# A change to a kernel

A Trainium2 kernel in Tile. Each change is traced through the code before it is run; then its result is given, and at the end why.

## The inputs

From the reference program:

~~~python
D_MODEL = 1024
BATCH = 1
SEQ = 128
DEPTH = 2
DEC_BATCH = 1
DEC_SEQ = 1024
PAST_LEN = 128
GRID_W = 64
HEAD_DIM = 64
N_ATT_HEADS = 4
ATT_WIDTH = N_ATT_HEADS * 2 * HEAD_DIM
N_FOURIER_GROUPS = 4
FOURIER_GROUP_DIM = 64
FOURIER_WIDTH = N_FOURIER_GROUPS * FOURIER_GROUP_DIM
N_GMLP_HEADS = 4
GMLP_HEAD_DIM = 64
GMLP_WIDTH = N_GMLP_HEADS * GMLP_HEAD_DIM
CHUNK = 128
MIX_WIDTH = ATT_WIDTH + FOURIER_WIDTH + GMLP_WIDTH
IN_WIDTH = 4 * ATT_WIDTH + 2 * FOURIER_WIDTH + 3 * GMLP_WIDTH
ROPE_THETA = 10000.0
DEEPNORM_ALPHA = (2.0 * DEPTH) ** 0.25
DEEPNORM_BETA = (8.0 * DEPTH) ** -0.25
LN_EPS = 1e-5
RMS_EPS = 1e-5
BLOCK_Q = 128
kernel_name = 'hybrid_diffattn_fnet_gmlp_flow_step'
_drawn_inputs = setup_inputs
def setup_inputs(seed: int = 0) -> dict:
    key = jax.random.key(seed)
    ks = jax.random.split(key, 20)
    f32 = jnp.float32
    def nrm(k, shape, s):
        return jax.random.normal(k, shape, f32) * s
    return {
        'x_prompt': nrm(ks[0], (BATCH, SEQ, D_MODEL), 1.0),
        'x_sample': nrm(ks[1], (DEC_BATCH, DEC_SEQ, D_MODEL), 1.0),
        'c': nrm(ks[2], (DEC_BATCH, D_MODEL), 1.0),
        'cache_k': nrm(ks[3], (DEC_BATCH, DEPTH, N_ATT_HEADS, PAST_LEN, 2 * HEAD_DIM), 1.0),
        'cache_v': nrm(ks[4], (DEC_BATCH, DEPTH, N_ATT_HEADS, PAST_LEN, 2 * HEAD_DIM), 1.0),
        'c_ctx': nrm(ks[5], (D_MODEL,), 1.0),
        'w_ada': nrm(ks[6], (DEPTH, D_MODEL, 3 * D_MODEL), D_MODEL ** -0.5),
        'b_ada': nrm(ks[7], (DEPTH, 3 * D_MODEL), 0.02),
        'w_in': nrm(ks[8], (DEPTH, D_MODEL, IN_WIDTH), D_MODEL ** -0.5),
        'w_out': nrm(ks[9], (DEPTH, MIX_WIDTH, D_MODEL), DEEPNORM_BETA * MIX_WIDTH ** -0.5),
        'lam_q1': nrm(ks[10], (DEPTH, HEAD_DIM), 0.1),
        'lam_k1': nrm(ks[11], (DEPTH, HEAD_DIM), 0.1),
        'lam_q2': nrm(ks[12], (DEPTH, HEAD_DIM), 0.1),
        'lam_k2': nrm(ks[13], (DEPTH, HEAD_DIM), 0.1),
        'subln_w': 1.0 + nrm(ks[14], (DEPTH, 2 * HEAD_DIM), 0.02),
        'fourier_w': nrm(ks[15], (DEPTH, N_FOURIER_GROUPS, FOURIER_GROUP_DIM, FOURIER_GROUP_DIM), FOURIER_GROUP_DIM ** -0.5),
        'gmlp_ws': nrm(ks[16], (DEPTH, N_GMLP_HEADS, CHUNK, CHUNK), CHUNK ** -0.5),
        'gmlp_bs': nrm(ks[17], (DEPTH, N_GMLP_HEADS, CHUNK), 0.02),
        'ln_g': 1.0 + nrm(ks[18], (DEPTH, D_MODEL), 0.02),
        'ln_b': nrm(ks[19], (DEPTH, D_MODEL), 0.02),
    }
def setup_inputs(seed=0):
    import zlib
    import numpy as np
    out = dict(_drawn_inputs(seed))
    spreads = {}
    factors = {'cache_k': 6.319,
     'cache_v': 5.984,
     'lam_q1': 8.0,
     'lam_k1': 8.0,
     'lam_q2': 5.034,
     'lam_k2': 4.164,
     'subln_w': 8.0,
     'gmlp_bs': 8.0}
    for name, (base, spread) in spreads.items():
        noise = np.random.default_rng([zlib.crc32(name.encode()), seed]).standard_normal(out[name].shape)
        drawn = base * np.exp(spread * noise) if base else spread * noise
        out[name] = __import__('jax').numpy.asarray(drawn.astype(out[name].dtype))
    for name, factor in factors.items():
        out[name] = (out[name] * factor).astype(out[name].dtype)
    return out
~~~

## The kernel

This version passes the check below. Parts that the changes do not touch are left out, as marked.

~~~python
import math
from contextlib import ExitStack
import numpy as np
import concourse.bass as bass
import concourse.tile as tile
from concourse import mybir
from concourse._compat import with_exitstack
F32 = mybir.dt.float32
F32R = mybir.dt.float32r
AF = mybir.ActivationFunctionType
ALU = mybir.AluOpType
AX = mybir.AxisListType
D = 1024
L = 2
H = 4
SEQ_S = 1024
SEQ_P = 128
NT = 9
TOK = 1152
CH = 384
KT = 8
ALPHA = (2.0 * L) ** 0.25
LN_EPS = 1e-5
# ... lines 24 to 40 stand in the diff
    cp = ctx.enter_context(tc.tile_pool(name="cp", bufs=1))
    hp = ctx.enter_context(tc.tile_pool(name="hp", bufs=1))
    wp = ctx.enter_context(tc.tile_pool(name="wp", bufs=3))
    bp = ctx.enter_context(tc.tile_pool(name="bp", bufs=1))
    st = ctx.enter_context(tc.tile_pool(name="st", bufs=4))
    ps = ctx.enter_context(tc.tile_pool(name="ps", bufs=1, space=bass.MemoryType.PSUM))
    dr = ctx.enter_context(tc.tile_pool(name="dr", bufs=1, space=bass.MemoryType.DRAM))
    def psS(shape=(128, 3, 512), name="S"):
        return ps.tile(list(shape), F32, name=name, tag="S", bufs=2)
    def psM(shape=(128, 512), name="mm"):
        return ps.tile(list(shape), F32, name=name, tag="mm", bufs=2)
    def tW(shape, name="w", dt=F32R):
        return wp.tile(list(shape), dt, name=name, tag="W", bufs=3)
    def tX(shape, name="x", dt=F32):
        tag = X_TAGS.get(name, "X")
        return wp.tile(list(shape), dt, name=name, tag=tag, bufs=X_BUFS[tag])
    def tB(tag, shape, name, dt=F32R):
        return bp.tile(list(shape), dt, name=name, tag=tag, bufs=2)
    def tR(shape=(128, TOK), name="r", dt=F32):
        return bp.tile(list(shape), dt, name=name, tag="R", bufs=3)
    def tP(shape=(128, TOK), name="p", dt=F32):
        return bp.tile(list(shape), dt, name=name, tag="P", bufs=3)
    def tA(shape=(128, 2, NT, 256), name="a", dt=F32R):
        return bp.tile(list(shape), dt, name=name, tag="A", bufs=1)
    def small(shape, name, bufs=3, dt=F32):
        return st.tile(list(shape), dt, name=name, tag=name, bufs=bufs)
    cs = cp.tile([128, 256], F32, name="cs")
    sp.dma_start(cs, cst[:, 0:256])
    ident, onesm = cs[:, 0:128], cs[:, 128:256]
    rp = cp.tile([128, 2, SEQ_S], F32, name="rp")
    epsr = cp.tile([128, 1], F32, name="epsr")
    halfn = cp.tile([128, 1], F32, name="halfn")
    dve.memset(epsr, RMS_EPS)
    dve.memset(halfn, -0.5)
    sel2 = cp.tile([128, 2, 2], F32, name="sel2")
    dve.memset(sel2, 0.0)
# ... lines 77 to 82 stand in the diff
    mix_d = [dr.tile([128, NT, 6, 128], F32, name=f"mix_{l}") for l in range(L)]
# ... lines 84 to 111 stand in the diff
        return ba
    def mods_finish(l, part, acc, ba):
        for n in range(2):
            dve.tensor_tensor(ba[:, n * 512:(n + 1) * 512], acc[n], ba[:, n * 512:(n + 1) * 512], op=ALU.add)
        if part == 2:
            sp.dma_start(gate_d[l], ba)
            return
        pt = psM((128, KT, 2), "modt")
        for kt in range(KT):
            pe.transpose(pt[:, kt, :], ba[:, kt * 128:(kt + 1) * 128], ident[0:2, 0:2])
        if part == 1:
# ... lines 123 to 171 stand in the diff
        for i in range(2):
            dve.bn_stats(bs[:, i], src[:, i * 512:(i + 1) * 512])
        mv = small([128, 2], "mv")
        dve.bn_aggr(mv, bs)
        rs = small([128, 2], "rs")
        dve.tensor_scalar(rs[:, 0:1], mv[:, 1:2], LN_EPS, None, op0=ALU.add)
        pool.tensor_tensor(rs[:, 1:2], rs[:, 0:1], halfn, op=ALU.pow)
        return mv[:, 0:1], rs[:, 1:2]
    def normalize(dst, src, on_act=False):
        mu, rstd = norm_stats(src)
        if on_act:
            nb = small([128, 1], "nb")
            dve.scalar_tensor_tensor(nb, mu, -1.0, rstd, op0=ALU.mult, op1=ALU.mult)
            act.activation(dst, src, AF.Identity, bias=nb, scale=rstd)
# ... lines 186 to 194 stand in the diff
        for c in range(3):
            Hc[c] = hp.tile([128, 2, KT, CH], F32R, name=f"H{c}", tag=f"H{c}", bufs=1)
    def make_h(l, t, xn):
        cnd = 1 if t == 8 else 0
        c, o = t // 3, (t % 3) * 128
        for half in range(2):
            ks = slice(half * 4, half * 4 + 4)
            h32 = tX([128, 4, 128], "h32")
            pt = psS((128, 4, 128), "xt")
            for j in range(4):
                kt = half * 4 + j
                pe.transpose(pt[:, j, :], xn[:, kt * 128:(kt + 1) * 128], ident)
            for j in range(4):
                kt = half * 4 + j
                sc, sh = modT[l][:, 1, kt, cnd:cnd + 1], modT[l][:, 0, kt, cnd:cnd + 1]
                if half == 0 or l:
                    act.activation(h32[:, j], pt[:, j], AF.Identity, bias=sh, scale=sc)
                else:
                    dve.tensor_scalar(h32[:, j], pt[:, j], sc, sh, op0=ALU.mult, op1=ALU.add)
# ... lines 214 to 240 stand in the diff
        z = psM((128, len(ts), 256), "zt")
        for i, t in enumerate(ts):
# ... lines 243 to 253 stand in the diff
        act.activation(tmp, tmp, AF.Ln, bias=1.0)
        act.activation(tmp, tmp, AF.Exp, scale=-1.0)
        dve.tensor_tensor(dst, z, tmp, op=ALU.mult)
    def rotate(z, c, scale, dst, prompt):
        n = CH if c < 2 else 256
        zz = tX([128, CH], "zz")
        sh = tX([128, CH], "sh")
        act.activation(zz, z, AF.Copy, scale=scale)
        if c == 2:
            act.activation(prompt, zz[:, 256:384], AF.Copy)
        sl = slice(c * CH, c * CH + n)
# ... lines 265 to 275 left out
    class KUnit:
        def __init__(self, l, h):
            self.u = (l, U_K + h)
            self.l, self.h = l, h
        def begin(self):
            K = self.K = tB("K", [128, 2, TOK], "K")
            kp = self.kp = small([128, 128], "kp", 2)
            kc = tX([128, 128], "kc")
            sp.dma_start(kc, ckT[self.l, self.h])
            split_k(K, slice(SEQ_S, TOK), kc)
            res["k", self.l, self.h] = K, kp
        def chunk(self, c, z):
            r = rotate(z, c, 1.0, None, self.kp)
            split_k(self.K, slice(c * CH, c * CH + r.shape[1]), r)
            if c == 2:
                sp.dma_start(new_k[self.l, self.h], self.kp)
    class QUnit:
        def __init__(self, l, h):
            self.u = (l, U_Q + h)
            self.key = ("q", l, h)
        def begin(self):
            self.r, self.p = tR(name="qr"), small([128, 128], "qp", 2)
            res[self.key] = self.r, self.p
        def chunk(self, c, z):
            rotate(z, c, 0.125, self.r, self.p)
    class VUnit:
        def __init__(self, l, h):
            self.u = (l, U_V + h)
            self.l, self.h = l, h
        def begin(self):
            V = self.V = tB("V", [128, 2, NT, 128], "V")
            self.vp = small([128, 128], "vp", 2)
            vc = tX([128, 128], "vc")
            sp.dma_start(vc, cv[self.l, self.h])
            act.activation(V[:, 0, 8], vc, AF.Copy)
# ... lines 311 to 319 stand in the diff
            n = 3 if c < 2 else 2
            sl = slice(3 * c, 3 * c + n)
            act.activation(V[:, 0, sl], pt[:, :n], AF.Copy)
            if c == 2:
                act.activation(self.vp, pt[:, 2], AF.Copy)
                sp.dma_start(new_v[self.l, self.h], self.vp)
            dve.tensor_tensor(V[:, 1, sl], pt[:, :n], f(V[:, 0, sl]), op=ALU.subtract)
    class GUnit:
        def __init__(self, l, u, key):
            self.u = (l, u)
            self.key = key
        def begin(self):
            self.gs = res[self.key] = tR(name="gs")
        def chunk(self, c, z):
            silu_to(self.gs[:, c * CH:(c + 1) * CH], z, tX([128, CH], "gt"))
    finished = set()
# ... lines 336 to 360 stand in the diff
        def fill(self, ns):
            self.debt += ns
            while self.gens and self.debt > 0:
                try:
# ... lines 365 to 373 stand in the diff
            self.debt = 0.0
    def softmax_diff(l, p1, p2, zz, name):
# ... lines 376 to 385 stand in the diff
        act.activation(m, ms, AF.Identity, bias=epsr)
        act.activation(sq[:, :n], m, AF.Ln)
        act.activation(sq[:, :n], sq[:, :n], AF.Exp, scale=-0.5)
        pool.tensor_tensor(m, m, sq[:, :n], op=ALU.mult)
        pool.tensor_tensor(m, m, sq[:, :n], op=ALU.mult)
        pool.tensor_tensor(gs[:, sl], gs[:, sl], sq[:, :n], op=ALU.mult)
        dve.scalar_tensor_tensor(gs[:, sl], m, 3.0, gs[:, sl], op0=ALU.subtract, op1=ALU.mult)
    class Head:
# ... lines 394 to 398 left out
        def pack(self, p):
            qr, qs = self.qr, slice(p * 256, p * 256 + 256)
            Q = self.Q = tX([128, 3, 256], "Q", F32R)
# ... lines 402 to 404 left out
            act.activation(Q[0:64, 1], qr[64:128, qs], AF.Copy)
            pool.tensor_tensor(Q[0:64, 2], qr[0:64, qs], f(Q[0:64, 0]), op=ALU.subtract)
            pool.tensor_tensor(Q[64:128, 2], qr[64:128, qs], f(Q[64:128, 1]), op=ALU.subtract)
            return Q
        def score(self, Q, i, m, zz):
            S, K = psS(), self.K
            ql = slice((i % 2) * 128, (i % 2) * 128 + 128)
            r = slice(64 * m, 64 * m + 64)
# ... lines 413 to 418 stand in the diff
            dve.tensor_reduce(nm, S[:, :, :CH], axis=AX.XY, op=ALU.max, negate=True)
            P = tP(name="P")
            act.activation(P.rearrange("p (c k) -> p c k", c=3), S[:, :, :CH], AF.Exp, bias=nm,
                           accum_out=zz[:, m:m + 1])
            return P
        def transpose(self, i, a):
            if i % 2 == 0:
                self.A = tA()
            T = psS((128, 3, 4, 128), "T")
            ql = slice((i % 2) * 128, (i % 2) * 128 + 128)
            for kt in range(NT):
                pe.transpose(T[:, kt // 3, kt % 3, :], a[:, kt * 128:(kt + 1) * 128], ident)
            hi = self.A[:, 0, :, ql].rearrange("p (c k) q -> p c k q", c=3)
            lo = self.A[:, 1, :, ql].rearrange("p (c k) q -> p c k q", c=3)
            act.activation(hi, T[:, :, 0:3], AF.Copy)
            dve.tensor_tensor(lo, T[:, :, 0:3], f(hi), op=ALU.subtract)
        def values(self, p):
            pv = psS((128, 2, 256), "pv")
            for kt in range(NT):
# ... lines 438 to 472 stand in the diff
        done = None
        side = Stream()
        for n in range(8 * H + 2):
# ... lines 476 to 482 stand in the diff
                    Q = Qn
# ... lines 484 to 511 stand in the diff
                    th.transpose(ti, ta)
# ... lines 513 to 520 stand in the diff
                turn = hd, i, p1
    TG = [[0, 1], [2, 3], [4, 5], [6, 7], [8]]
    def local_u(l):
        ug = res["u", l] = tB("V", [128, NT, 256], "ug", F32)
        w = load_w256(l, U_U)
        for ts in TG:
            z = yield from mm_tok(w, ts)
            act.activation(ug[:, ts[0]:ts[-1] + 1], z, AF.Copy)
        w = load_w256(l, U_GM)
        for ts in TG:
            z = yield from mm_tok(w, ts)
            t = tX([128, 2, 256], "gmt")[:, :len(ts)]
            g = tX([128, 2, 256], "gmg")[:, :len(ts)]
            silu_to(g, z, t)
            sl = ug[:, ts[0]:ts[-1] + 1]
            pool.tensor_tensor(sl, sl, g, op=ALU.mult)
    def local_vm(l):
        vm = res["vm", l] = tB("K", [128, NT, 256], "vm", F32)
        w = load_w256(l, U_VM)
        for ts in TG:
# ... lines 541 to 553 left out
            for i in range(n):
                sl = v[:, i // H, (i % H) * 64:(i % H) * 64 + 64]
                dve.tensor_scalar(sl, sl, mv[:, i, 0:1], rs[:, i:i + 1], op0=ALU.subtract, op1=ALU.mult)
    def local_f(l):
        ff = [tX((128, 4, 256), "ff") for _ in range(2)]
        fp = small([128, 1, 256], "fp", 1)
        res["f", l] = ff, fp
        w = load_w256(l, U_F)
        for ts in TG:
            z = yield from mm_tok(w, ts)
            t = ts[0] % 4
            act.activation(fp if ts[0] == 8 else ff[ts[0] // 4][:, t:t + 2], z, AF.Copy)
# ... lines 566 to 595 left out
    def split(hi, lo, src, eng=None):
        act.activation(hi, src, AF.Copy)
        (eng or pool).tensor_tensor(lo, src, f(hi), op=ALU.subtract)
# ... lines 599 to 601 left out
        bd = tX([128, 2, 128], "bd")
        pool.memset(bd, 0.0)
        pw = psS((128, 2, 64), "pw")
        bds = tX([128, 2, 128], "bds")
# ... lines 606 to 611 left out
        bdr = tX([128, 2, 2, 128], "bdr", F32R)
# ... lines 613 to 615 left out
        for hf in range(2):
# ... lines 617 to 621 left out
    def local_fourier(l):
# ... lines 623 to 627 left out
        bdr, fo = [], []
# ... lines 629 to 640 left out
        dftp = tX((128, 256), "dftp")
        sp.dma_start(dftp, cst[:, 512:768])
        for j in range(2):
# ... lines 644 to 683 left out
            vs = tX((128, 2, 256), "vs")
# ... lines 685 to 691 left out
    def load_w_out(l):
        wo = {}
        def load(kt, hi, lo):
            raw = tX((128, D), "woraw")
# ... lines 696 to 698 left out
        for kt, tg in ((0, "V"), (1, "K")):
# ... lines 700 to 704 left out
        for i, kt in enumerate((2, 3, 6)):
# ... lines 706 to 708 left out
        t = tB("V", [128, 2, D], "wob")
        load(7, t[:, 0], t[:, 1])
        ta = tA((128, 4, D), "woa")
        for i, kt in enumerate((4, 5)):
            load(kt, ta[:, 2 * i], ta[:, 2 * i + 1])
        return wo
    MIX = (0, 1, 2, 3, 6, 7, 4, 5)
    def out_proj(l, wo):
# ... lines 717 to 729 stand in the diff
            sp.dma_start(x, x1_d[t] if l else (xp if t == 8 else xs[t * 128:(t + 1) * 128]))
            mx = tW((128, 2, KT, 128), "mx")
            split(mx[:, 0, 0:6], mx[:, 1, 0:6], mr, dve if t == 8 else pool)
            for j in range(2):
                split(mx[:, 0, 6 + j], mx[:, 1, 6 + j], F[j][:, t * 128:(t + 1) * 128])
            r = tX((128, D), "rr")
            for n in range(2):
                z = psM((128, 512), "y")
                ns = slice(n * 512, (n + 1) * 512)
                i = 0
                for k, kt in enumerate(MIX):
                    for a, b in PASSES:
                        pe.matmul(z, lhsT=mx[:, a, k, :], rhs=wo[kt][b][:, ns], start=i == 0, stop=i == 23)
# ... lines 743 to 750 stand in the diff
            if l + 1 < L:
                sp.dma_start(x1_d[t], r)
                normalize(x, r, on_act=True)
# ... lines 754 to 779 stand in the diff
        post = Stream(local_gmlp(l))
        fill.gens.append(Units([GUnit(l, U_GF + j, ("gf", l, j)) for j in range(2)]).gen(range(2)))
        fill.fill(1000)
        four = None
        while fill.gens:
            post.fill(700)
            fill.fill(1500)
        post.drain()
        four = Stream(local_fourier(l))
        four.drain()
# ... lines 790 to 795 left out
def _constants():
# ... lines 797 to 810 left out
    rope = np.zeros((128, 2, SEQ_S), np.float32)
# ... lines 812 to 815 left out
        rope[p, 0] = np.cos(ang)
        rope[p, 1] = np.sin(ang) * (1 if half else -1)
# ... lines 818 to 825 left out
    dft = dft.astype(np.float32)
    d = dft.reshape(2, 2, 2, 128, 512).transpose(0, 1, 3, 2, 4).reshape(2, 2, 128, 1024)
    return cst, rope, d
def kernel(**inputs):
    import concourse.bacc as bacc
    from concourse.bass_utils import run_bass_kernel_spmd
    a = {k: np.asarray(v) for k, v in inputs.items()}
    cst, rope, dft = _constants()
# ... lines 834 to 840 stand in the diff
        "w_out": a["w_out"],
# ... lines 842 to 848 stand in the diff
        "ln_g": a["ln_g"],
        "ln_b": a["ln_b"],
        "cst": cst,
        "rope": rope,
        "dft": dft,
    }
    outs = {"y_s": (SEQ_S, D), "y_p": (SEQ_P, D), "new_k": (L, H, 128, SEQ_P), "new_v": (L, H, SEQ_P, 128)}
    arrays = {f"in_{k}_dram": np.ascontiguousarray(v) for k, v in arrays.items()}
# ... lines 857 to 865 left out
~~~

## The check

Each version is built for the chip and then run in the instruction-level simulator with its race detector on. The run must end, and the outputs must be finite and agree with the reference within bounds. A version can fail by a data race, a semaphore race, a deadlock, NaN or inf, wrong values, a read of memory that it has not written, or a refusal by the build. The simulator fills memory that was never written with NaN and refuses most reads of bytes that still belong to an earlier tile. Tile gives a tile its slot at its first write; tiles of one tag take their slots in the order in which the code first writes them, while other ready work may be reordered; a deadlock over slots is found when the kernel is built. The race detector takes semaphore waits and drains, with what follows from them, as order. Queue order serves between TensorE's matmuls and transposes, except in the row-tile case below; on another engine it does not order a compute instruction's write after an earlier compute instruction's read, whatever the distance. It also counts as data races, when nothing orders them, two engines on one PSUM bank and 32-partition quadrant, reads included; two matmuls from different row tiles of one tiling mode into one bank and quadrant; and two Pool instructions in which different Q7 cores both read or both write the same 16 partitions, the cores being counted from each operand's start partition. A wait on an engine's compute instruction covers its earlier compute instructions. Most reads of SBUF or PSUM bytes last written under another tensor's name are refused, padding included.

## Change 1, to the kernel above

~~~diff
--- before.py
+++ after.py
@@ -24,17 +24,29 @@
 RMS_EPS = 1e-5
 LAM_INIT = [0.8 - 0.6 * math.exp(-0.3 * l) for l in range(L)]
 SWAP = [k ^ 16 for k in range(32)]
+PACE = 2
+SHARE = [1, 1, 1, 1]
 EARLY, LATE = 200, 0
-FILL = [1700, 1700, 1700, 3800]
+MODS_POOL = (1, 5)
+MHEAD = 2
+MFILL = 500
+START_X = (1, 1, 1, 1, 1, 1, 1, 2)
+START_W = (0, 0, 1, 2, 0, 0, 0, 0)
+H_POOL = ()
+AFF = 3
+NACT = ()
+NEARLY = 6
+SPLIT = ()
+FILL = [1500, 1500, 1700, 3000]
 U_Q, U_K, U_V, U_G, U_F, U_GF, U_U, U_VM, U_GM = 0, 4, 8, 12, 16, 18, 20, 22, 24
-X_TAGS = {"wr": ("wraw", "woraw", "wada", "tabr", "mr"), "z": ("zz", "sh", "gt", "vT", "h32", "gmt", "gmg", "fot", "vs", "bd", "pqp", "ws", "kc", "vc"), "Q": ("Q", "bdr", "wsr"),
-          "sq": ("sq", "wft", "dftp", "msq", "bds")}
+X_TAGS = {"wr": ("wraw", "woraw", "wada", "tabr", "mr", "ba"), "z": ("zz", "sh", "gt", "vT", "gmt", "gmg", "fot", "vs", "bd", "pqp", "ws", "kc", "vc", "Pp", "modacc"), "Q": ("Q", "bdr", "wsr", "h32"),
+          "sq": ("sq", "wft", "dftp", "msq", "bds", "cb", "cs4")}
 X_BUFS = {"wr": 2, "z": 3, "Q": 2, "sq": 3, "X": 2}
 X_TAGS = {n: t for t, names in X_TAGS.items() for n in names}
 def f(ap):
     return ap.bitcast(F32)
 @with_exitstack
-def backbone_step(ctx, tc, xs, xp, cT, w_ada, b_ada, w_in, w_out, ckT, cv, lamv, sub, wf, wsT, bsT,
+def backbone_step(ctx, tc, xs, xp, cT, w_ada, b_ada, w_in, w_out, ckT, cv, lamv, wf, wsT, bsT,
                   ln_g, ln_b, cst, rope, dft, y_s, y_p, new_k, new_v):
     nc = tc.nc
     pe, dve, act, pool, sp = nc.tensor, nc.vector, nc.scalar, nc.gpsimd, nc.sync
@@ -77,6 +89,8 @@
     for c in range(2):
         dve.memset(sel2[:, c, c:c + 1], 1.0)
     csil = cp.tile([128, KT, 2], F32, name="csil")
+    cs4 = tX([128, KT, 4], "cs4", F32R)
+    cb = tX([128, 34], "cb")
     modT = [cp.tile([128, 2, KT, 2], F32, name=f"modT{l}") for l in range(L)]
     gate_d = dr.tile([L, 2, D], F32, name="gate_d")
     x1_d = [dr.tile([128, D], F32, name=f"x1_{t}") for t in range(NT)]
@@ -84,28 +98,29 @@
     neglam = cp.tile([128, L], F32, name="neglam")
     subs = cp.tile([128, L], F32, name="subs")
     def silu_c():
-        c_in = tX([128, KT * 2], "zz")
-        sp.dma_start(c_in, cT)
+        sp.dma_start(cb, cT)
+        c_in = cb[:, 0:16]
         e = tX([128, KT * 2], "gt")
         t = act.activation(e, c_in, AF.Tanh, scale=0.5)
         with tc.issue_after(t.ins):
             act.preload_act_table_set("natural_log_exp_and_others")
         dve.tensor_scalar(e, e, 0.5, 0.5, op0=ALU.mult, op1=ALU.add)
-        dve.tensor_tensor(csil.rearrange("p k c -> p (k c)"), c_in, e, op=ALU.mult)
+        c2 = csil.rearrange("p k c -> p (k c)")
+        dve.tensor_tensor(c2, c_in, e, op=ALU.mult)
+        dve.tensor_copy(cs4[:, :, 0:2], csil)
+        dve.tensor_tensor(cs4[:, :, 2:4], csil, f(cs4[:, :, 0:2]), op=ALU.subtract)
     def small_consts():
-        lt = tX([128, 512], "lamt")
+        lt = tB("K", [128, 512], "lamt", F32)
         sp.dma_start(lt, lamv.partition_broadcast(128))
-        pr = tX([128, 256], "lamp")
+        pr = tB("V", [128, 256], "lamp", F32)
         dve.tensor_tensor(pr, lt[:, 0:256], lt[:, 256:512], op=ALU.mult)
         s = tX([128, 4], "gt")
         dve.tensor_reduce(s, pr.rearrange("p (a d) -> p a d", a=4), axis=AX.X, op=ALU.add)
         act.activation(s, s, AF.Exp)
-        sb = tX([128, L], "zz")
-        sp.dma_start(sb, sub)
         for l in range(L):
             dve.scalar_tensor_tensor(neglam[:, l:l + 1], s[:, L + l:L + l + 1], -LAM_INIT[l], s[:, l:l + 1],
                                      op0=ALU.add, op1=ALU.subtract)
-            dve.tensor_scalar(subs[:, l:l + 1], sb[:, l:l + 1], -0.5 * (1.0 - LAM_INIT[l]), None, op0=ALU.mult)
+            dve.tensor_scalar(subs[:, l:l + 1], cb[:, 32 + l:33 + l], -0.5 * (1.0 - LAM_INIT[l]), None, op0=ALU.mult)
     def mods_bias(l, part):
         ba = tX([2, D], "ba")
         sp.dma_start(ba, b_ada[l, part * D:(part + 1) * D].partition_broadcast(2))
@@ -123,49 +138,27 @@
             dve.tensor_scalar(modT[l][:, 1], pt, 1.0, None, op0=ALU.add)
         else:
             dve.tensor_copy(modT[l][:, 0], pt)
-    def mods_first():
-        ba = {part: mods_bias(0, part) for part in (1, 0)}
-        acc = {1: [psM((2, 512), "macc") for _ in range(2)]}
-        am = psS((2, 2, 512), "macc")
-        acc[0] = [am[:, 0], am[:, 1]]
-        x0 = []
-        for part, tags in ((1, "AVV"), (0, "KKWW")):
-            src, kt = {}, 0
-            for tg in tags:
-                n = 4 if tg == "A" else 2
-                t = (tA((128, n, D), "wa", F32) if tg == "A" else tW((128, n, D), "wa", F32) if tg == "W"
-                     else tB(tg, (128, n, D), "wa", F32))
-                for i in range(0, n, 2):
-                    k2 = kt + i
-                    sp.dma_start(t[:, i:i + 2], w_ada[0, k2 * 128:(k2 + 2) * 128, part * D:(part + 1) * D]
-                                 .rearrange("(k p) n -> p k n", p=128))
-                    src[k2], src[k2 + 1] = t[:, i], t[:, i + 1]
-                kt += n
-            for kt in range(KT):
-                for n in range(2):
-                    pe.matmul(acc[part][n], lhsT=csil[:, kt, :], rhs=src[kt][:, n * 512:(n + 1) * 512],
-                              start=kt == 0, stop=kt == KT - 1)
-            mods_finish(0, part, acc[part], ba[part])
-            if part == 1:
-                x0 = [load_x0(t) for t in range(3)]
-        return x0
     def mods(l, part):
         acc = [tX([128, D], "macc") for _ in range(2)]
         for kt in range(KT):
             w = tX([128, D], "wada")
             sp.dma_start(w, w_ada[l, kt * 128:(kt + 1) * 128, part * D:(part + 1) * D])
             for c in range(2):
-                with tc.high_priority(offset=-LATE):
-                    if kt == 0:
-                        dve.tensor_scalar(acc[c], w, csil[:, kt, c:c + 1], None, op0=ALU.mult)
-                    else:
-                        dve.scalar_tensor_tensor(acc[c], w, csil[:, kt, c:c + 1], acc[c], op0=ALU.mult, op1=ALU.add)
+                k = csil[:, kt, c:c + 1]
+                if kt == 0:
+                    dve.tensor_scalar(acc[c], w, k, None, op0=ALU.mult)
+                elif c == 1 and kt in MODS_POOL:
+                    act.activation(w, w, AF.Copy, scale=k)
+                    pool.tensor_tensor(acc[c], acc[c], w, op=ALU.add)
+                else:
+                    dve.scalar_tensor_tensor(acc[c], w, k, acc[c], op0=ALU.mult, op1=ALU.add)
             yield 1000
-        mres = psM((2, 512), "mres"), psM((2, 512), "mres")
+        ba = mods_bias(l, part)
+        mres = psS((2, 2, 512), "mres")
         for n in range(2):
             for c in range(2):
-                pe.matmul(mres[n], lhsT=sel2[:, c], rhs=acc[c][:, n * 512:(n + 1) * 512], start=c == 0, stop=c == 1)
-        mods_finish(l, part, mres, mods_bias(l, part))
+                pe.matmul(mres[:, n], lhsT=sel2[:, c], rhs=acc[c][:, n * 512:(n + 1) * 512], start=c == 0, stop=c == 1)
+        mods_finish(l, part, [mres[:, n] for n in range(2)], ba)
         yield 1000
     def norm_stats(src):
         bs = small([128, 2, 6], "bns")
@@ -186,9 +179,11 @@
         else:
             dve.tensor_scalar(dst, src, mu, rstd, op0=ALU.subtract, op1=ALU.mult)
     def load_x0(t):
-        xn = (tR if t % 2 else tP)((128, D), "x0")
+        if t in (5, 6, 8):
+            xn = tX((128, D), "x0") if t == 5 else tB("K" if t == 6 else "V", (128, D), "x0", F32)
+        else:
+            xn = (tR if t % 2 else tP)((128, D), "x0")
         sp.dma_start(xn, xp if t == 8 else xs[t * 128:(t + 1) * 128])
-        normalize(xn, xn)
         return xn
     Hc = {}
     def new_h():
@@ -214,27 +209,127 @@
             hi, lo = Hc[c][:, 0, ks, o:o + 128], Hc[c][:, 1, ks, o:o + 128]
             act.activation(hi, h32, AF.Copy)
             pool.tensor_tensor(lo, h32, f(hi), op=ALU.subtract)
-    def load_unit(l, u, hi, lo):
-        raw = tX([128, KT, 128], "wraw")
+    def make_h_pair(l, c, kp, xs3):
+        h32 = tX([128, 2, CH], "h32")
+        if c == 1 and kp % 2 == 0:
+            pts = [psM((128, CH), "xt") for _ in range(2)]
+        else:
+            pt = psS((128, 2, 512), "xt")
+            pts = [pt[:, 0, :CH], pt[:, 1, :CH]]
+        for j in range(2):
+            kt = 2 * kp + j
+            pt = pts[j]
+            for i, xn in enumerate(xs3):
+                pe.transpose(pt[:, i * 128:(i + 1) * 128], xn[:, kt * 128:(kt + 1) * 128], ident)
+            for cnd, sl in ((0, slice(0, 256 if c == 2 else CH)), (1, slice(256, CH))):
+                if cnd == 0 or c == 2:
+                    sc, sh = modT[l][:, 1, kt, cnd:cnd + 1], modT[l][:, 0, kt, cnd:cnd + 1]
+                    if j and c >= AFF:
+                        dve.tensor_scalar(h32[:, j, sl], pt[:, sl], sc, sh, op0=ALU.mult, op1=ALU.add)
+                    else:
+                        act.activation(h32[:, j, sl], pt[:, sl], AF.Identity, bias=sh, scale=sc)
+        ks = slice(2 * kp, 2 * kp + 2)
+        hi, lo = Hc[c][:, 0, ks], Hc[c][:, 1, ks]
+        act.activation(hi, h32, AF.Copy)
+        (pool if c * 4 + kp in H_POOL else dve).tensor_tensor(lo, h32, f(hi), op=ALU.subtract)
+    def start(proj):
+        raw = [hp.tile([128, 3, KT, 256], F32, name="wa", tag=f"H{c}", bufs=1) for c in (1, 2)]
+        raw.append(tA((128, 2, KT, 256), "wa", F32))
+        raw = [r[:, i] for r in raw for i in range(r.shape[1])]
+        xn = []
+        Hc[0] = hp.tile([128, 2, KT, CH], F32R, name="H0", tag="H0", bufs=1)
+        z = psS(name="z")
+        def project(q):
+            for kt in (2 * q, 2 * q + 1):
+                for i in range(3):
+                    for n, (a, b) in enumerate(((0, 0), (0, 1), (1, 0))):
+                        pe.matmul(z[:, i, :CH], lhsT=proj.w[i][:, a, kt, :], rhs=Hc[0][:, b, kt, :],
+                                  start=kt == 0 and n == 0, stop=kt == KT - 1 and n == 2)
+        for q in range(4):
+            cols = slice(q * 256, q * 256 + 256)
+            for part in (1, 0):
+                b = 2 * q + 1 - part
+                w = raw[b]
+                sp.dma_start(w, w_ada[0, :, part * D + q * 256:part * D + q * 256 + 256].rearrange("(k p) n -> p k n", p=128))
+                if b == 3:
+                    small_consts()
+                for _ in range(START_X[b]):
+                    xn.append(load_x0(len(xn)))
+                    if len(xn) <= NEARLY:
+                        normalize(xn[-1], xn[-1], on_act=len(xn) in NACT)
+                for _ in range(START_W[b]):
+                    proj.load_to(proj.loaded, "wraw2" if proj.loaded else "wraw")
+                n = 4 if b in SPLIT else 2
+                acc = psM((n, 256), "macc")
+                if b in SPLIT:
+                    for hf in range(2):
+                        hl = tB("KV"[hf], (128, 2, 4, 256), "was")
+                        split(hl[:, 0], hl[:, 1], w[:, 4 * hf:4 * hf + 4], dve)
+                        for e, m in ((0, 4), (1, 2)):
+                            for k in range(4):
+                                kt = 4 * hf + k
+                                pe.matmul(acc[0:m], lhsT=cs4[:, kt, 0:m], rhs=hl[:, e, k],
+                                          start=kt == e == 0, stop=e == 1 and kt == KT - 1)
+                else:
+                    for kt in range(KT):
+                        pe.matmul(acc, lhsT=csil[:, kt, :], rhs=w[:, kt], start=kt == 0, stop=kt == KT - 1)
+                sb = tX([n, 256], "modacc")
+                act.activation(sb, acc, AF.Copy)
+                pt = psM((128, 2, n), "modt")
+                for j in range(2):
+                    pe.transpose(pt[:, j], sb[:, j * 128:(j + 1) * 128], ident[0:n, 0:n])
+                m = modT[0][:, part, 2 * q:2 * q + 2]
+                bias = cb[:, 16 + part * KT + 2 * q:18 + part * KT + 2 * q].unsqueeze(2).to_broadcast([128, 2, 2])
+                dve.scalar_tensor_tensor(m, pt[:, :, 0:2], float(part), bias, op0=ALU.add, op1=ALU.add)
+                if n == 4:
+                    dve.tensor_tensor(m, m, pt[:, :, 2:4], op=ALU.add)
+            make_h_pair(0, 0, q, xn[:3])
+            if q:
+                project(q - 1)
+                proj.units[q - 1].begin()
+        project(3)
+        sp.dma_start(rp, rope)
+        for c in (1, 2):
+            Hc[c] = hp.tile([128, 2, KT, CH], F32R, name=f"H{c}", tag=f"H{c}", bufs=1)
+        late = []
+        for i in range(NEARLY, 6):
+            normalize(xn[i], xn[i], on_act=i + 1 in NACT)
+        for kp in range(4):
+            make_h_pair(0, 1, kp, xn[3:6])
+            if kp < 3:
+                late.append(proj.units[kp].chunk(0, z[:, kp, :CH]))
+        for g in late:
+            if g:
+                g()
+        for _ in proj.gen(range(0, 3), together=True, chunks=(1,)):
+            pass
+        for i in range(max(NEARLY, 6), 9):
+            normalize(xn[i], xn[i], on_act=i + 1 in NACT)
+        for kp in range(4):
+            make_h_pair(0, 2, kp, xn[6:9])
+    def load_unit(l, u, hi, lo, eng=pool, name="wraw"):
+        raw = tX([128, KT, 128], name)
         sp.dma_start(raw, w_in[l, u].rearrange("p (k m) -> p k m", k=KT))
         act.activation(hi, raw, AF.Copy)
-        pool.tensor_tensor(lo, raw, f(hi), op=ALU.subtract)
-    def load_w128(l, u):
+        eng.tensor_tensor(lo, raw, f(hi), op=ALU.subtract)
+    def load_w128(l, u, name="wraw"):
         w = tW([128, 2, KT, 128], "w128")
-        load_unit(l, u, w[:, 0], w[:, 1])
+        load_unit(l, u, w[:, 0], w[:, 1], name=name)
         return w
     def load_w256(l, u):
         whi, wlo = tW([128, KT, 256], "whi"), tW([128, KT, 256], "wlo")
         for j in range(2):
-            load_unit(l, u + j, whi[:, :, j * 128:(j + 1) * 128], wlo[:, :, j * 128:(j + 1) * 128])
+            load_unit(l, u + j, whi[:, :, j * 128:(j + 1) * 128], wlo[:, :, j * 128:(j + 1) * 128], dve if j else pool)
         return whi, wlo
-    def mm_dims(w, c):
+    def mm_dims(w, c, late=None):
         z = psM((128, CH), "z")
         n = 0
         for kt in range(KT):
             for a, b in ((0, 0), (0, 1), (1, 0)):
                 pe.matmul(z, lhsT=w[:, a, kt, :], rhs=Hc[c][:, b, kt, :], start=n == 0, stop=n == 23)
                 n += 1
+            if kt == 3 and late:
+                late()
             yield 486
         return z
     def mm_tok(w, ts):
@@ -243,11 +338,16 @@
             c, o = t // 3, (t % 3) * 128
             n = 0
             for kt in range(KT):
-                for a, b in ((0, 0), (0, 1), (1, 0)):
+                for a in range(2):
                     pe.matmul(z[:, i, :], lhsT=Hc[c][:, a, kt, o:o + 128],
-                              rhs=w[b][:, kt, :], start=n == 0, stop=n == 23)
+                              rhs=w[0][:, kt, :], start=n == 0, stop=False)
                     n += 1
-                yield 327
+                yield 218
+            for kt in range(KT):
+                pe.matmul(z[:, i, :], lhsT=Hc[c][:, 0, kt, o:o + 128],
+                          rhs=w[1][:, kt, :], start=False, stop=kt == KT - 1)
+                if kt % 2:
+                    yield 218
         return z
     def silu_to(dst, z, tmp):
         act.activation(tmp, z, AF.Exp, scale=-1.0)
@@ -311,9 +411,11 @@
             pool.tensor_tensor(V[:, 1, 8], vc, f(V[:, 0, 8]), op=ALU.subtract)
             res["v", self.l, self.h] = V, self.vp
         def chunk(self, c, z):
-            V = self.V
             vT = tX([128, CH], "vT")
             act.activation(vT, z, AF.Copy)
+            return lambda: self.turn(c, vT)
+        def turn(self, c, vT):
+            V = self.V
             pt = psM((128, 3, 128), "vt")
             for j in range(3):
                 pe.transpose(pt[:, j], vT[:, j * 128:(j + 1) * 128], ident)
@@ -336,25 +438,30 @@
     class Units:
         def __init__(self, units):
             self.units, self.w, self.loaded = units, {}, 0
-        def load_to(self, i):
+        def load_to(self, i, name="wraw"):
             while self.loaded <= min(i, len(self.units) - 1):
-                self.w[self.loaded] = load_w128(*self.units[self.loaded].u)
+                self.w[self.loaded] = load_w128(*self.units[self.loaded].u, name)
                 self.loaded += 1
-        def gen(self, which, together=False):
+        def gen(self, which, together=False, chunks=(0, 1, 2)):
+            late = None
             for g in ([which] if together else [[i] for i in which]):
                 self.load_to(g[-1])
-                for i in g:
-                    self.units[i].begin()
-                for c in range(3):
+                if chunks[0] == 0:
                     for i in g:
-                        z = yield from mm_dims(self.w[i], c)
-                        self.units[i].chunk(c, z)
-                        if c == 0 and i == g[0]:
+                        self.units[i].begin()
+                for c in chunks:
+                    for i in g:
+                        z = yield from mm_dims(self.w[i], c, late)
+                        with tc.high_priority(offset=LATE):
+                            late = self.units[i].chunk(c, z)
+                        if c == chunks[0] and i == g[0]:
                             self.load_to(g[-1] + 1)
                         yield 0
-                for i in g:
+                for i in g if chunks[-1] == 2 else ():
                     del self.w[i]
                     finished.add(self.units[i].u)
+            if late:
+                late()
     class Stream:
         def __init__(self, *gens):
             self.gens, self.debt = list(gens), 0.0
@@ -365,9 +472,11 @@
                     self.debt -= next(self.gens[0])
                 except StopIteration:
                     self.gens.pop(0)
+            if not self.gens:
+                self.debt = 0.0
         def until(self, *units):
             while self.gens and not finished.issuperset(units):
-                self.debt = min(self.debt, 0.0)
+                self.debt = 0.0
                 self.fill(1)
         def drain(self):
             self.fill(float("inf"))
@@ -376,10 +485,12 @@
         rz = small([128, 2], "rz")
         dve.reciprocal(rz, zz)
         pool.tensor_scalar(p2, p2, rz[:, 1:2], neglam[:, l:l + 1], op0=ALU.mult, op1=ALU.mult)
-        dve.scalar_tensor_tensor(p1, p1, rz[:, 0:1], p2, op0=ALU.mult, op1=ALU.add)
-    def finish_o(l, o, ms, n, gs, sl):
+        return dve.scalar_tensor_tensor(p1, p1, rz[:, 0:1], p2, op0=ALU.mult, op1=ALU.add)
+    def square_o(o, n):
         sq = tX([128, 256], "sq")
         act.activation(sq[:, :n], o, AF.Square)
+        return sq
+    def finish_o(l, o, ms, sq, n, gs, sl):
         pe.matmul(ms, lhsT=onesm, rhs=sq[:, :n], start=True, stop=True)
         dve.scalar_tensor_tensor(gs[:, sl], o, subs[:, l:l + 1], gs[:, sl], op0=ALU.mult, op1=ALU.mult)
         m = tX([128, 256], "msq")[:, :n]
@@ -413,6 +524,7 @@
             for n in range(3):
                 pe.matmul(S[:, n, :CH], lhsT=Q[:, m, ql], rhs=K[:, m, n * CH:(n + 1) * CH],
                           start=True, stop=False)
+            for n in range(3):
                 pe.matmul(S[:, n, :CH], lhsT=Q[r, 2, ql], rhs=K[r, m, n * CH:(n + 1) * CH],
                           start=False, stop=True)
             nm = small([128, 1], "nm", 4)
@@ -438,35 +550,34 @@
                 for e, (a, b) in enumerate(((0, 0), (0, 1), (1, 0))):
                     pe.matmul(pv[:, 0, :], lhsT=self.V[:, a, kt, :], rhs=self.A[:, b, kt, :],
                               start=kt == 0 and e == 0, stop=kt == 8 and e == 2)
-            finish_o(self.l, pv[:, 0, :], pv[:, 1, :], 256, self.gs, slice(p * 256, (p + 1) * 256))
+            sq = square_o(pv[:, 0], 256)
+            return lambda: finish_o(self.l, pv[:, 0], pv[:, 1], sq, 256, self.gs, slice(p * 256, (p + 1) * 256))
         def store(self):
             sp.dma_start(mix_d[self.l][:, :, self.h, :], self.gs.rearrange("p (t k) -> p t k", t=NT))
         def prompt(self):
             l = self.l
             nm = small([128, 2], "nmp", 2)
             zz = small([128, 2], "zzp", 2)
-            P = self.qp, self.kp
-            S = [None, None]
+            P = tX([128, 2, 128], "Pp")
             for m in range(2):
-                S[m] = psM((128, 128), "sp")
+                S = psM((128, 128), "sp")
                 r = slice(64 * m, 64 * m + 64)
-                pe.matmul(S[m], lhsT=self.qp[r, :], rhs=self.kp[r, :], start=True, stop=True)
-                dve.tensor_reduce(nm[:, m:m + 1], S[m], axis=AX.X, op=ALU.max, negate=True)
-                if m == 0:
-                    yield 1
-            for m in range(2):
-                act.activation(P[m], S[m], AF.Exp, bias=nm[:, m:m + 1], accum_out=zz[:, m:m + 1])
-            yield 1
-            softmax_diff(l, P[0], P[1], zz, "p")
+                pe.matmul(S, lhsT=self.qp[r, :], rhs=self.kp[r, :], start=True, stop=True)
+                dve.tensor_reduce(nm[:, m:m + 1], S, axis=AX.X, op=ALU.max, negate=True)
+                act.activation(P[:, m], S, AF.Exp, bias=nm[:, m:m + 1], accum_out=zz[:, m:m + 1])
+                yield 0.5 * PACE
+            softmax_diff(l, P[:, 0], P[:, 1], zz, "p")
+            yield 0.5 * PACE
             pt = psM((128, 128), "atp")
-            pe.transpose(pt, P[0], ident)
-            aT = P[1]
+            pe.transpose(pt, P[:, 0], ident)
+            aT = self.qp
             act.activation(aT, pt, AF.Copy)
-            yield 1
+            yield 0.5 * PACE
             pv = psM((128, 2, 128), "pvp")
             pe.matmul(pv[:, 0], lhsT=self.vp, rhs=aT, start=True, stop=True)
-            finish_o(l, pv[:, 0], pv[:, 1], 128, self.gs, slice(SEQ_S, TOK))
-    STEPS = 28
+            sq = square_o(pv[:, 0], 128)
+            yield 0.5 * PACE
+            finish_o(l, pv[:, 0], pv[:, 1], sq, 128, self.gs, slice(SEQ_S, TOK))
     def attention(l, fill):
         hd = Qn = None
         turn = None
@@ -476,7 +587,7 @@
             h, i = min(n // 8, H - 1), n % 8
             if n < 8 * H:
                 if i == 0:
-                    fill.until((l, U_K + h), (l, U_Q + h))
+                    fill.until((l, U_K + h), (l, U_Q + h), (l, U_V + h))
                     hd = Head(l, h)
                     Qn = hd.pack(0)
                 if i % 2 == 0:
@@ -484,28 +595,34 @@
                 zz = small([128, 2], "zz2", 4)
                 with tc.high_priority(offset=EARLY):
                     p1 = hd.score(Q, i, 0, zz)
-                side.fill(1)
-                yield h
+                with tc.high_priority(offset=EARLY):
+                    side.fill(1)
+                yield h, 0
                 with tc.high_priority(offset=EARLY):
                     p2 = hd.score(Q, i, 1, zz)
                 if i % 2 == 0 and i < 6:
                     Qn = hd.pack(i // 2 + 1)
-                side.fill(1)
-                yield h
+                with tc.high_priority(offset=EARLY):
+                    side.fill(1)
+                yield h, 1
             if done:
                 if done[1] == 0:
-                    fill.until((l, U_V + done[0].h), (l, U_G + done[0].h))
+                    fill.until((l, U_G + done[0].h))
                     done[0].begin_values()
                 with tc.high_priority(offset=EARLY):
-                    done[0].values(done[1])
+                    finish = done[0].values(done[1])
+                with tc.high_priority(offset=EARLY):
+                    side.fill(1)
+                yield h, 2
+                with tc.high_priority(offset=EARLY):
+                    finish()
                 if done[1] == 0:
                     side.gens.append(done[0].prompt())
                 if done[1] == 3:
-                    side.drain()
+                    with tc.high_priority(offset=EARLY):
+                        side.drain()
                     done[0].store()
                 done = None
-                side.fill(1)
-                yield h
             if turn:
                 th, ti, ta = turn
                 with tc.high_priority(offset=EARLY):
@@ -513,8 +630,9 @@
                 if ti % 2 == 1:
                     done = th, ti // 2
                 turn = None
-                side.fill(1)
-                yield h
+                with tc.high_priority(offset=EARLY):
+                    side.fill(1)
+                yield h, 3
             if n < 8 * H:
                 with tc.high_priority(offset=EARLY):
                     softmax_diff(l, p1, p2, zz, "s")
@@ -717,13 +835,13 @@
         gate = tR((128, D), "gate")
         ln = tB("K", [128, 2, D], "ln", F32)
         lng, lnb = ln[:, 0], ln[:, 1]
-        sp.dma_start(gate, gate_d[l, 1:2, :].partition_broadcast(128))
+        sp.dma_start(gate, gate_d[l, 0:1, :].partition_broadcast(128))
         sp.dma_start(lng, ln_g[l:l + 1].partition_broadcast(128))
         sp.dma_start(lnb, ln_b[l:l + 1].partition_broadcast(128))
         F = [res.pop(("F", l, j)) for j in range(2)]
         if l + 1 < L:
             new_h()
-        for t in (8, 0, 1, 2, 3, 4, 5, 6, 7):
+        for t in (0, 1, 2, 3, 4, 5, 8, 6, 7):
             mr = tX((128, 6, 128), "mr")
             sp.dma_start(mr, mix_d[l][:, t])
             x = tP((128, D), "xr")
@@ -743,8 +861,9 @@
                         i += 1
                 dve.tensor_tensor(r[:, ns], z, gate[:, ns], op=ALU.mult)
                 dve.scalar_tensor_tensor(r[:, ns], x[:, ns], ALPHA, r[:, ns], op0=ALU.mult, op1=ALU.add)
-            if t == 8:
-                sp.dma_start(gate, gate_d[l, 0:1, :].partition_broadcast(128))
+            if t in (5, 8):
+                c = 1 if t == 5 else 0
+                sp.dma_start(gate, gate_d[l, c:c + 1, :].partition_broadcast(128))
             normalize(r, r, on_act=True)
             pool.tensor_tensor(r, r, lng, op=ALU.mult)
             dve.tensor_tensor(r, r, lnb, op=ALU.add)
@@ -754,26 +873,26 @@
                 make_h(l + 1, t, x)
             else:
                 sp.dma_start(y_p if t == 8 else y_s[t * 128:(t + 1) * 128], r)
-    silu_c()
-    new_h()
-    x0 = mods_first()
-    for t in range(NT):
-        make_h(0, t, x0[t] if t < 3 else load_x0(t))
-        if t == 2:
-            small_consts()
-            sp.dma_start(rp, rope)
-    for l in range(L):
+    def projection(l):
         units = []
         for h in range(H):
-            units += [KUnit(l, h), QUnit(l, h), VUnit(l, h), GUnit(l, U_G + h, ("g", l, h))]
-        proj = Units(units)
-        fill = Stream(proj.gen(range(0, 3), together=True), proj.gen(range(3, 4 * H)),
-                      local_u(l), local_vm(l), local_f(l))
+            units += [KUnit(l, h), VUnit(l, h), QUnit(l, h), GUnit(l, U_G + h, ("g", l, h))]
+        return Units(units)
+    silu_c()
+    proj = projection(0)
+    start(proj)
+    for l in range(L):
+        if l:
+            proj = projection(l)
+        fill = Stream(proj.gen(range(0, 3), together=True, chunks=(0, 1, 2) if l else (2,)), proj.gen(range(3, 4 * H)),
+                      local_vm(l), local_u(l), local_f(l))
         extra = [mods(l, 2)] + ([mods(l + 1, 0), mods(l + 1, 1)] if l + 1 < L else [])
         extra = Stream(*extra)
-        for h in attention(l, fill):
-            fill.fill(FILL[h])
-            extra.fill(300)
+        with tc.manual_schedule(engines={mybir.EngineType.PE}):
+            for n, (h, step) in enumerate(attention(l, fill)):
+                fill.fill(FILL[h] * SHARE[step])
+                if h >= MHEAD:
+                    extra.fill(MFILL)
         extra.drain()
         fill.drain()
         wo = load_w_out(l)
@@ -834,7 +953,8 @@
     arrays = {
         "xs": a["x_sample"][0],
         "xp": a["x_prompt"][0],
-        "cT": np.stack([a["c"][0], a["c_ctx"]], -1).reshape(KT, 128, 2).transpose(1, 0, 2).reshape(128, 16),
+        "cT": np.concatenate([np.stack([a["c"][0], a["c_ctx"]], -1).reshape(KT, 128, 2).transpose(1, 0, 2)
+                              .reshape(128, 16), a["b_ada"][0, :2 * D].reshape(16, 128).T, a["subln_w"].T], 1),
         "w_ada": a["w_ada"],
         "b_ada": a["b_ada"].reshape(L, 1, 3 * D)[:, 0],
         "w_in": a["w_in"].reshape(L, KT, 128, 26, 128).transpose(0, 3, 2, 1, 4).reshape(L, 26, 128, 1024),
@@ -842,7 +962,6 @@
         "ckT": a["cache_k"][0].transpose(0, 1, 3, 2),
         "cv": a["cache_v"][0],
         "lamv": np.concatenate([a[n].reshape(-1) for n in ("lam_q1", "lam_q2", "lam_k1", "lam_k2")]).reshape(1, 512),
-        "sub": a["subln_w"].T,
         "wf": a["fourier_w"].reshape(L, 2, 128, 64),
         "wsT": a["gmlp_ws"].transpose(0, 3, 1, 2),
         "bsT": a["gmlp_bs"].transpose(0, 2, 1),
~~~

### Trace

1. Hunks in order.
- Constants: `START_X` sums to 9, `START_W` to 3, `SPLIT=()`, `NEARLY=6`, `AFF=3`. Tags: "ba" moves to wr (2 slots), "h32" to Q (2), "Pp" and "modacc" to z (3), "cb" and "cs4" to sq (3). `sub` is dropped.
- New tiles `cs4`, `cb`; `silu_c` loads `cb` [128,34] and writes `cs4`.
- `small_consts`: `lt` on K, `pr` on V, `subs` read from `cb[:,32+l]`.
- `mods_first` removed. `mods`: an act/pool variant, `mres` on S, `ba` loaded earlier.
- `load_x0`: t=5 on X, 6 on K, 8 on V, no normalize.
- New `make_h_pair` and `start`: raw weights in H1, H2, A; `z` holds one S slot.
- `load_unit` takes an engine and a name; "wraw2" falls to tag X.
- `mm_dims` gets a `late` callback; `mm_tok` reorders passes; `VUnit.turn` is deferred; `gen` takes chunks.
- `Stream` debt; `square_o` split from `finish_o`; the `score` loop split in two.
- `values` returns a lambda; `prompt` rewritten; `attention` yields reordered.
- `out_proj`: order of t and gate reloads. Main loop: unit order K,V,Q,G and `tc.manual_schedule` on PE. Host: `cT` widened.

2. `cb` layout. Columns 0:16 hold c, 16:32 hold `b_ada[0,:2D]` as [128,16], 32:34 hold `subln_w.T`. The bias slice `16+part*8+2q : 18+part*8+2q` gives 24:26 for part 1, q=0, and 22:24 for part 0, q=3. Feature kt*128+p sits in column part*8+kt, which matches. `float(part)` adds the 1 for the scale only, as `mods_finish` did. `cs4` is written and, with `SPLIT` empty, never read, so its sq slot frees at once. `cb` is last read at q=3, before attention uses sq.

3. Slots in `start`. `raw` has 3+3+2 = 8 views for b=0..7. Each H tile is 3·8·256·4 = 24576 B, equal to 2·8·384·4. The A tile is 16384 B, below 18432. x tiles: 0,2,4 on P (3 slots), 1,3,7 on R (3), 5 on X, 6 on K, 8 on V.
- X holds two "wraw2" tiles (b=3) and x5 (b=5); x5 waits for a split that depends on nothing later.
- K: `lt` (b=3), K head 0 (q=1), x6 takes the slot of `lt`.
- V: `pr`, V head 0 (q=2), x8 takes the slot of `pr`.
- R: x1, x3, x7 fill it. `QUnit.begin` only declares `qr`. Its first write is `chunk(0)` at kp=2. x1 was released by `make_h_pair(0,0,3)`, so the slot is free.
- `xn[:3]` at q=0 holds only two tiles: b=0 and b=1 each load one.

4. That last count needs following. At q=0, part 1 gives b=0 and `START_X[0]=1`; part 0 gives b=2·0+1−0=1 and `START_X[1]=1`. So `len(xn)=2` when `make_h_pair(0, 0, 0, xn[:3])` runs, and the slice yields x0 and x1 only. Is there another load before it? `load_x0` is called only in that loop; `small_consts` loads no x. At q=1 the length is 4, so later trips get three tiles. The sum 9 agrees with NT, but the distribution leaves q=0 one short.

5. What that trip does. c=0, so `pt = psS((128,2,512),"xt")` and `pts[j] = pt[:, j, :384]`. The loop `for i, xn in enumerate(xs3)` transposes into columns 0:128 and 128:256 of each bank. The reader is `act.activation(h32[:, j, sl], pt[:, sl], AF.Identity, ...)` with `sl = slice(0, CH)` because c≠2, so it reads columns 0:384. Columns 256:384 of both banks have no writer under this tile. Did an earlier tile write them? This is the first S tile written: `z = psS(name="z")` gets its slot at `project(0)`, traced at q=1, and `acc` and `modt` use tag mm. `silu_c` touches no PSUM. The bytes were never written, so the read meets either a refusal or the NaN fill. It happens for kt=0 and kt=1 on every schedule.

6. If the read is tolerated, NaN goes into `h32[:, :, 256:384]`, then `Hc[0][:, :, 0:2, 256:384]`. No later line rewrites kt 0,1 of chunk 0 for layer 0. `project(0)` carries it into `z[:, i, 256:384]`, so K, V and Q for tokens 256..383 and then all softmax rows are affected. The first event remains the read of unwritten PSUM.

7. Could the build refuse or deadlock earlier? S slots: `xt`(q0) takes one, `xt`(q1) the other, `z` reuses the first after its reads. `xt`(q2), `xt`(q3) rotate in the second. For c=1, kp=0 and 2 use mm, kp=1 and 3 use the free S slot, while `z` is released at kp=2. mm per b: `acc`, then `modt`, each read at once. `project` writes three separate banks with one `start` each. `Hc[1]` and `Hc[2]` wait on raw tiles whose last readers are b=2 and b=5. W: three units are loaded; `load_to(3)` in the chunk 1 pass declares a fourth whose write waits until chunk 2 frees w[0]. That act copy is traced before the `make_h_pair(0,2,…)` act work; outside the manual block ready work may be reordered, so this is a possible stall and not a certain one.

8. Space. The X tag: "macc", "rr", "ff" and "wraw2" are 4096 B, unchanged. `h32` [128,2,384] is 3072 B, equal to Q [128,3,256]. "ba" is 4096 B on wr, equal to "wraw". No tag grows in the printed lines.

9. `mods`. "ba" takes a wr slot after all eight "wada" tiles, then is read by `mods_finish`. `act.activation(w, w, AF.Copy, scale=k)` overwrites w after the c=0 DVE read, on one tile whose dependencies Tile tracks. Pool operands are SBUF. `mres[:, n]` are two banks, each started at c=0.

10. `mm_tok`: group i finishes with `stop` before group i+1 starts in the same bank; the columns are disjoint and complete, and all 24 products remain. `score`: each bank n gets its `start` matmul and then its closing one. For m=1 the 64-row matmul starts at partition 64 and follows full-array ones into that bank; the three 64-row matmuls go to three different banks.

11. `prompt`: `aT = self.qp` is written after both score matmuls read `qp`. Each `S` is its own mm tile. `values`: `pv` holds one S slot across `yield h, 2`; fill work that needs S (`mres`) uses the other, and `finish()` follows. How `tc.manual_schedule` fixes PE order is not printed; a slot deadlock there cannot be shown from these lines.

12. `out_proj`: gate row 0 for t=0..5, row 1 loaded after t=5 for t=8, row 0 after t=8 for 6 and 7. This matches `cnd`.

13. Weighing. The fault of steps 4 and 5 is certain on every schedule and comes in the first `make_h_pair` call. A build deadlock (steps 7 and 11) would come sooner but is only possible. The forecast is failure at the activation reading `pt[:, 0:384]` with 256:384 unwritten, reported as a read of unwritten memory, with NaN as the second reading.

Verdict before the run: it reads memory that it has not written, or goes out of bounds (chance of passing: 4 in 100).

### Result

The version read memory that it had not written, or went out of bounds.

~~~text
RuntimeError: Attempt to read data for psum tensor xt_173 (id: 6) accessed memory that's partially uninitialized
~~~

## Trying a fix

Steps 4 and 5 found this fault: xt_173 is a PSUM tile "xt" of make_h_pair, partly unwritten because START_X supplies two tiles where q=0 needs three. Moving one load from b=7 to b=1 supplies the third and keeps the total at 9.

~~~diff
--- before.py
+++ after.py
@@ -31,5 +31,5 @@
 MHEAD = 2
 MFILL = 500
-START_X = (1, 1, 1, 1, 1, 1, 1, 2)
+START_X = (1, 2, 1, 1, 1, 1, 1, 1)
 START_W = (0, 0, 1, 2, 0, 0, 0, 0)
 H_POOL = ()
~~~

x0, x1 and x2 now exist before the first make_h_pair, so columns 0:384 are transposed. P still holds x0, x2, x4 and R x1, x3, x7. x5 still follows both wraw2 tiles, x6 follows lt and K head 0, x8 follows pr and V head 0. No tile grows. The remaining risk is a later fault, such as a slot deadlock in the scheduled attention, that this read hid. Chance of passing: 83 in 100.

The patched version passed the check.

The run confirms the cause, though not on a chip. The patch cures the fault: x2 is transposed at q=0. It gives up the late placing of x2 to x7, each now requested one value of `b` earlier. Moving the load from b=7 to b=0 instead would also supply x2 before that call (not run). The forecast's "a slot deadlock ... that this read hid" is false: the build finds such deadlocks, and the failing version had been built before the read was refused.

## Why change 1 failed

Each `make_h_pair` call needs three x tiles in its slice, because its activations together read the full width whatever `len(xs3)` is. The code gives the width, and the message shows that the unwritten part is refused.

The removed `make_h` start-up path transposed one tile and read only that tile's columns.

A chip would compute wrong values (not run): the Trainium skill, "PSUM — Partial Sum Buffer", states that a kernel finds zeros in PSUM or what an earlier kernel left there, so kt 0 and 1 of `Hc[0]` for tokens 256..383 would lack x2's features.

The trace in hindsight. The forecast was right, and steps 4 and 5 decided it. Two side remarks are false by the code, and the forecast rests on neither. Step 2 says `cs4` is never read, but `silu_c` reads `cs4[:, :, 0:2]` in the subtraction that fills its other half. Step 6 says all softmax rows are affected, but layer 0's prompt rows use `qp` and `kp`, which `rotate` fills from chunk 2 only. The result settles step 5's choice between refusal and NaN: the read was refused, so step 6 was not reached. The build succeeded, which closes the possible slot deadlocks of steps 7 and 11, and the patched version keeps those lines. Step 8's sizes covered printed lines only.

To carry over. Where a table of counts paces loads into a list that is consumed by a slice such as `xn[:3]`, check the running length at each consumer, not only the total, since a short slice raises nothing. Then compare the columns written in the PSUM tile with the fixed width that is read.
